# A change to a kernel

A Trainium2 kernel in raw Bass. Each change is traced through the code before it is run; then its result is given, and at the end why.

## The inputs

From the reference program:

~~~python
D_MODEL = 1024
BATCH = 1
SEQ = 256
DEPTH = 2
GRID_W = 64
CTX_LEN = 256
N_MIXERS = 2
Q_BLOCK = 128
NORM_EPS = 1e-6
ROPE_THETA = 10000.0
N_MOD = 6
MLA_HEADS = 8
MLA_Q_RANK = 384
MLA_KV_RANK = 256
MLA_NOPE_DIM = 128
MLA_ROPE_DIM = 64
MLA_V_DIM = 128
GQA_HEADS = 8
GQA_KV_HEADS = 2
GQA_GROUP = GQA_HEADS // GQA_KV_HEADS
GQA_HEAD_DIM = 128
PEER_HEADS = 8
PEER_N_KEYS = 128
PEER_N_EXPERTS = PEER_N_KEYS * PEER_N_KEYS
PEER_KEY_DIM = 256
PEER_HALF_DIM = PEER_KEY_DIM // 2
PEER_TOPK = 16
PEER_CHUNK = 128
kernel_name = 'hybrid_mla_gqa_peer_dit'
_drawn_inputs = setup_inputs
def setup_inputs(seed: int = 0) -> dict:
    key = jax.random.key(seed)
    ks = jax.random.split(key, 64)
    counter = [0]
    def nrm(shape, scale):
        k = ks[counter[0]]
        counter[0] += 1
        return jax.random.normal(k, shape, jnp.float32) * scale
    def gain(n):
        return 1.0 + nrm((n,), 0.02)
    d = D_MODEL
    inp = {
        'x': nrm((BATCH, SEQ, d), 1.0),
        'c': nrm((BATCH, d), 1.0),
        'ctx': nrm((BATCH, CTX_LEN, d), 1.0),
        'c_ctx': nrm((d,), 1.0),
    }
    for i in range(DEPTH):
        pre = 'l%d_' % i
        inp[pre + 'ada_w'] = nrm((d, N_MOD * d), 0.5 * d ** -0.5)
        inp[pre + 'ada_b'] = nrm((N_MOD * d,), 0.01)
        inp[pre + 'norm_mix'] = gain(d)
        inp[pre + 'norm_ffn'] = gain(d)
        if i % N_MIXERS == 0:
            inp[pre + 'mla_w_in'] = nrm((d, MLA_Q_RANK + MLA_KV_RANK + MLA_ROPE_DIM), d ** -0.5)
            inp[pre + 'mla_q_norm'] = gain(MLA_Q_RANK)
            inp[pre + 'mla_w_uq'] = nrm((MLA_Q_RANK, MLA_HEADS * (MLA_NOPE_DIM + MLA_ROPE_DIM)), MLA_Q_RANK ** -0.5)
            inp[pre + 'mla_kv_norm'] = gain(MLA_KV_RANK)
            inp[pre + 'mla_w_ukv'] = nrm((MLA_KV_RANK, MLA_HEADS * (MLA_NOPE_DIM + MLA_V_DIM)), MLA_KV_RANK ** -0.5)
            inp[pre + 'mla_w_o'] = nrm((MLA_HEADS * MLA_V_DIM, d), (MLA_HEADS * MLA_V_DIM) ** -0.5)
        else:
            inp[pre + 'gqa_w_qkv'] = nrm((d, (GQA_HEADS + 2 * GQA_KV_HEADS) * GQA_HEAD_DIM), d ** -0.5)
            inp[pre + 'gqa_q_norm'] = gain(GQA_HEAD_DIM)
            inp[pre + 'gqa_k_norm'] = gain(GQA_HEAD_DIM)
            inp[pre + 'gqa_w_o'] = nrm((GQA_HEADS * GQA_HEAD_DIM, d), (GQA_HEADS * GQA_HEAD_DIM) ** -0.5)
        inp[pre + 'peer_w_query'] = nrm((d, PEER_HEADS * PEER_KEY_DIM), d ** -0.5)
        inp[pre + 'peer_k1'] = nrm((PEER_HEADS, PEER_N_KEYS, PEER_HALF_DIM), PEER_HALF_DIM ** -0.5)
        inp[pre + 'peer_k2'] = nrm((PEER_HEADS, PEER_N_KEYS, PEER_HALF_DIM), PEER_HALF_DIM ** -0.5)
        inp[pre + 'peer_u'] = nrm((PEER_N_EXPERTS, d), d ** -0.5)
        inp[pre + 'peer_v'] = nrm((PEER_N_EXPERTS, d), 1.0)
    inp['norm_out'] = gain(d)
    return inp
def setup_inputs(seed=0):
    import zlib
    import numpy as np
    out = dict(_drawn_inputs(seed))
    spreads = {}
    factors = {'l0_norm_mix': 4.983,
     'l0_mla_q_norm': 7.521,
     'l0_mla_kv_norm': 4.278,
     'l1_ada_b': 2.704,
     'l1_norm_mix': 8.0,
     'l1_gqa_q_norm': 8.0,
     'l1_gqa_k_norm': 8.0,
     'norm_out': 7.697,
     'l1_norm_ffn': 6.757}
    for name, (base, spread) in spreads.items():
        noise = np.random.default_rng([zlib.crc32(name.encode()), seed]).standard_normal(out[name].shape)
        drawn = base * np.exp(spread * noise) if base else spread * noise
        out[name] = __import__('jax').numpy.asarray(drawn.astype(out[name].dtype))
    for name, factor in factors.items():
        out[name] = (out[name] * factor).astype(out[name].dtype)
    return out
~~~

## The kernel

This version passes the check below. Parts that the changes do not touch are left out, as marked.

~~~python
import math
from contextlib import ExitStack
import numpy as np
import concourse.bass as bass
from concourse import mybir
F32, BF16, U32, I32 = mybir.dt.float32, mybir.dt.bfloat16, mybir.dt.uint32, mybir.dt.int32
ALU = mybir.AluOpType
ACT = mybir.ActivationFunctionType
AX = mybir.AxisListType
P = 128
D = 1024
KD = D // P
CTX, SEQ = 256, 256
TOK = CTX + SEQ
NC = TOK // P
CC = CTX // P
# ... lines 17 to 24 left out
TOPK = 16
MODW = 6 * D
LAYERS = 2
SH_A, SC_A, G_A, SH_F, SC_F, G_F = range(6)
LAT, CON = 0, 1
# ... lines 30 to 32 left out
RING = TOPK
IN_ROWS = 15
Q = 32
# ... lines 36 to 42 stand in the diff
SLOTS = UNITS * TOPK
GATE_AT, FFN_AT = (8 * TOPK - 4, 20 * TOPK, 40 * TOPK - 4), 11 * TOPK + 4
GQK = 1.0 / math.sqrt(P)
# ... lines 46 to 49 left out
def kind(c):
    return CON if c < CC else LAT
# ... lines 52 to 58 left out
class Turns:
# ... lines 60 to 62 left out
    def run(self, position):
        while self.due is not None and self.due <= position:
            self.due = next(self.program, None)
class Kernel:
# ... lines 67 to 69 left out
    def sem(self, name):
        self.names += 1
        handle = self.nc.alloc_semaphore(name=f"{name}_{self.names}")
        self.phase_sems.append(handle)
        return handle
# ... lines 75 to 84 left out
    def build(self):
        nc = self.nc
        with ExitStack() as ctx:
# ... lines 88 to 95 left out
            self.arena = sb("arena", [P, RING * 2 * D])
            self.aux = sb("aux", [P, 7296])
# ... lines 98 to 103 left out
    def ada_columns(self, vector, i):
        return vector[:, i * ADA:(i + 1) * ADA].rearrange("k (s n) -> s k n", s=NQ)
    def ada_load_rows(self, layer, i, rows, eng, loaded):
        bias = self.ada_columns(self.dram["ada_b"][layer:layer + 1, :], i)
        for s in range(NQ):
            eng.dma_start(rows[s * Q:s * Q + 2], bias[s].broadcast_to([2, 512])).then_inc(loaded, 16)
    def ada_load_gains(self, layer, pieces, gains, eng, loaded):
        for s in pieces:
            eng.dma_start(gains[s * Q:s * Q + 2], self.dram["gains"][layer, s:s + 1, :].broadcast_to([2, 512])).then_inc(loaded, 16)
    def ada_store(self, layer, i, rows, eng, stored):
        dst = self.ada_columns(self.modd[:, layer * MODW:(layer + 1) * MODW], i)
        for s in range(NQ):
            eng.dma_start(dst[s], rows[s * Q:s * Q + 2]).then_inc(stored, 16)
    def ada_products(self, bank, k, weights, cs):
        for s in range(NQ):
# ... lines 119 to 124 stand in the diff
        v = self.view
        A, X, S = self.arena, self.aux, self.small
        self.w_in = [v(A, 14336 + i * KD * HALF, KD, HALF) for i in range(2)]
# ... lines 128 to 133 left out
        self.w_o_first = v(A, 0, H, D)
# ... lines 135 to 145 left out
        self.qk = X[:, 4992:6528]
        self.rope_cols = X[:, 6528:6784]
        self.rope_rows = v(X, 6784, 2, 2 * ROPE)
        self.cs, self.cs_late = v(X, 3584, KD, Q), v(X, 4992, KD, Q)
        self.gcol = v(S, 0, 5)
        self.ident2 = S[:, 8:72]
        self.iota = S[:, 72:88]
        self.iota_i = v(S, 88, TOPK, dtype=I32)
        self.idx = v(S, 104, 4, TOPK, dtype=I32)
        self.gate = v(S, 168, 4, TOPK)
        self.a = v(S, 232, 2, TOPK)
        self.w = v(S, 264, 2, TOPK)
        self.stat = [v(S, 296 + 4 * i, NC) for i in range(4)]
        self.an_stat = [v(S, 312 + 8 * i, NC, 2) for i in range(4)]
        self.soft = [S[:, 344 + 16 * i:360 + 16 * i] for i in range(4)]
        self.top = S[:, 408:424]
        self.pos = v(S, 424, TOPK, dtype=U32)
        self.posi = v(S, 440, 2, TOPK, dtype=U32)
        self.sel = v(S, 472, 2, TOPK)
        self.indf = v(S, 504, 2, TOPK)
# ... lines 166 to 171 stand in the diff
        self.gkT, self.gV = v(A, 24576, GKV, TOK), v(A, 25600, NC, GKV * P)
        self.w_kv = v(A, 27648, KD, 512)
        self.probs_g, self.pT_g = v(A, 27648, 2, TOK), v(A, 28672, 2, TOK)
# ... lines 175 to 177 left out
        self.M1, self.M0 = S[:, 312:344], S[:, 576:640]
        self.mod_rows1, self.gain_g = qk[0:32, 1024:1152], v(qk, 1152, 2, P)
        self.rope_g = v(X, 6528, 2, 2 * P)
        self.k_temps = [v(hc, at, GKV, P) for at in (0, 256, 512)]
        self.q_temps = [v(qk, at, 4, P) for at in (0, 512, 1024)]
        self.tables = v(hc, D, 4, 2 * P)
        self.o_g, self.o_late = v(hc, 0, 2, P), v(hc, 0, H, P)
        self.wq_third, self.keys_third = [v(A, 29696, KD, P), v(qk, 0, KD, P)], v(qk, 1024, 2, NKEY)
        self.ffn_rows1 = [self.x[:, 0, :], self.x[:, 1, :], A[:, 26624:27648]]
        self.out_gain = self.x[:, 0, :]
        self.psq, self.pvar, self.pstd, self.prstd = (v(S, 576 + 32 * i, 8, 4) for i in range(4))
    def mod_row(self, layer, kd, seg):
        at = layer * MODW + seg * D
        return self.modd[kd:kd + 1, at:at + D].broadcast_to([P, D])
    def mod_line(self, layer, kd, seg):
        at = layer * MODW + seg * D
        return self.modd[kd:kd + 1, at:at + D]
    def w_query_tiles(self, layer, j):
        return self.dram["w_query"][layer, j].rearrange("p (k n) -> p k n", k=KD)
    def keys_of_job(self, layer, hd):
        return self.dram["keys"][layer, hd].rearrange("p (a n) -> p a n", a=2)
# ... lines 199 to 205 stand in the diff
            elif FIRST * TOPK <= n < FIRST * TOPK + len(start):
                pos = start[n - FIRST * TOPK]
            else:
                pos = min(self.usable(n), key=lambda p: (holder.get(p, -1), p))
            self.turn.append(1 + self.place.count(pos))
            self.place.append(pos)
            self.freed_by.append(holder.get(pos))
            holder[pos] = n
# ... lines 214 to 221 left out
    def trunk(self):
        nc, d, v, sem = self.nc, self.dram, self.view, self.sem
        self.places()
        self.ring_places()
        x, h, hT_at, bank, ident = self.x, self.h, self.hT_at, self.bank, self.ident
        cT, V, head_w = self.cT, self.V, self.head_w
        in_arena = v(self.arena, 0, 15, 2 * D)
# ... lines 229 to 235 stand in the diff
        qk_ctx = [[self.qk[:, 768 * i + 256 * j:768 * i + 256 * j + 256] for j in range(3)] for i in range(2)]
        probs_ctx, pT_ctx = v(self.aux, 3840, CC, CTX), v(self.aux, 4352, CC, CTX)
        next1 = [self.hT[0][:, :, P * i:P * i + P] for i in range(2)]
        wq_next, keys_next = [v(self.hT_lat_flat, KD * P * i, KD, P) for i in range(2)], v(self.aux, 4352, 2, NKEY)
        qn_lat, qr_lat = [self.qk[:, 512 * i:512 * i + 256] for i in range(2)], [self.qk[:, 512 * i + 256:512 * i + 512] for i in range(2)]
        kn_lat = self.qk[:, 1024:1536]
# ... lines 242 to 248 left out
        Q_BANK, S_BANK = bank[4], bank[5]
        scale = 1.0 / math.sqrt(NOPE + ROPE)
        steps = LAYERS * ADA_ROUNDS * KD
# ... lines 252 to 273 stand in the diff
        rstd0_done, m_done, m0_copied, x_lat_loaded, nt_moved = (sem(n) for n in ("rstd0_done", "m_done", "m0_copied", "x_lat_loaded", "nt_moved"))
        w_in_loaded = [sem(f"w_in_loaded{i}") for i in range(2)]
        small_loaded, w_uv_loaded, rope_lat_loaded = (sem(n) for n in ("small_loaded", "w_uv_loaded", "rope_lat_loaded"))
        w_o_loaded = [sem(f"w_o_loaded{i}") for i in range(2)]
        head_loaded = [sem(f"head_loaded{i}") for i in range(6)]
        part_loaded = [sem(f"part_loaded{i}") for i in range(4)]
        sq_done, mean_done, sqrt_done, h_ready, nt_done, nt_copied = (
            sem(n) for n in ("sq_done", "mean_done", "sqrt_done", "h_ready", "nt_done", "nt_copied"))
        a_done, asq_done, amean_done, asqrt_done, rstd_done, an_scaled, kr_done, an_read, at_done, at_copied, v_done, v_copied = (
            sem(n) for n in ("a_done", "asq_done", "amean_done", "asqrt_done", "rstd_done", "an_scaled", "kr_done", "an_read", "at_done", "at_copied", "v_done", "v_copied"))
        qp_done, kp_done, qn_copied, qr_copied, kn_copied, s_done, mx_done, exp_done, p_ready, pt_done, pt_copied, pv_done, o_copied = (
            sem(n) for n in ("qp_done", "kp_done", "qn_copied", "qr_copied", "kn_copied", "s_done", "mx_done", "softmax_exp_done", "p_ready", "pt_done", "pt_copied", "pv_done", "o_copied"))
        y_done, added, fsq_done, fmean_done, fsqrt_done, hf_ready, ft_done, ft_copied = (
            sem(n) for n in ("y_done", "added", "fsq_done", "fmean_done", "fsqrt_done", "hf_ready", "ft_done", "ft_copied"))
        wq_loaded, next_loaded, evac_done = [sem(f"wq_loaded{i}") for i in range(2)], sem("next_loaded"), sem("evac_done")
        keys_loaded, q_done, q_copied, sc_done, tops_done, later_copied, later_done = (
            sem(n) for n in ("keys_loaded", "q_done", "q_copied", "sc_done", "tops_done", "later_copied", "later_done"))
        iota_done, token, idx_ready, top_ready, gate_done = (sem(n) for n in ("iota_done", "token", "idx_ready", "top_ready", "gate_done"))
        gathered = [sem(f"gathered{i}") for i in range(16)]
        slots_free, dots_done, gelu_done, gate_ready, gid_done, diag_ready, acc_free = (
            sem(n) for n in ("slots_free", "dots_done", "gelu_done", "gate_ready", "gid_done", "diag_ready", "acc_free"))
        chain, warmed, part_used, acc_copied, closed = sem("chain"), sem("warmed"), sem("part_used"), sem("acc_copied"), sem("closed")
        kv_loaded, gqa_loaded, rows1_loaded = (
            sem(n) for n in ("kv_loaded", "gqa_loaded", "rows1_loaded"))
        w_q_loaded, w_o1_loaded = [sem(f"w_q_loaded{i}") for i in range(2)], [sem(f"w_o1_loaded{i}") for i in range(2)]
        m1_copied, line_landed, rows_spread = sem("m1_copied"), sem("line_landed"), sem("rows_spread")
        zsq_done, zmean_done, zsqrt_done, zrstd_done, z_ready, zt_done, zt_copied = (
            sem(n) for n in ("zsq_done", "zmean_done", "zsqrt_done", "zrstd_done", "z_ready", "zt_done", "zt_copied"))
        raw_done, psq_done, pmean_done, psqrt_done, raw_read, turned, ptr_done, ptr_copied, gv_copied = (
            sem(n) for n in ("raw_done", "psq_done", "pmean_done", "psqrt_done", "raw_read", "turned", "ptr_done", "ptr_copied", "gv_copied"))
        gy_done = sem("gy_done")
        out_ready, out_stored = sem("out_ready"), sem("out_stored")
# ... lines 306 to 363 left out
        with nc.Block() as block:
            @block.sync
# ... lines 366 to 373 stand in the diff
                    sp.dma_start(head_w[b], d["w_head"][hd]).then_inc(head_loaded[b], 16)
                def job(j):
# ... lines 376 to 383 left out
                for n in range(2):
                    ada(n)
                sp.dma_start(x[:, 0:CC], d["tokens"][:, 0:CC]).then_inc(x_ctx_loaded, 16)
                sp.dma_start(ident[:], d["ident"]).then_inc(ident_loaded, 16)
                for n in range(2, 8):
                    ada(n)
# ... lines 390 to 394 left out
                for n in range(8, 10):
                    ada(n)
# ... lines 397 to 400 left out
                for n in range(10, 14):
                    ada(n)
                head(2, False)
                head(3, False)
                for n in range(14, 32):
                    if n == 15:
                        sp.wait_ge(nt_done, 2 * CC)
                    ada(n)
# ... lines 409 to 439 stand in the diff
                for j in range(2, 7):
                    job(j)
# ... lines 442 to 449 left out
                sp.dma_start(self.gate_f[0:1], self.mod_line(0, CON, G_F)).then_inc(line_landed, 16)
# ... lines 451 to 460 left out
                for i, seg in enumerate((G_A, SC_F, SH_F)):
                    sp.dma_start(self.ffn_rows[0:1, i], self.mod_line(0, LAT, seg)).then_inc(line_landed, 16)
# ... lines 463 to 466 left out
                for kd in range(2):
                    sp.dma_start(self.mod_rows1[16 * kd:16 * kd + 16, :], self.modd[kd, MODW:MODW + 2 * D].rearrange("(r n) -> r n", n=P)).then_inc(gqa_loaded, 16)
                sp.dma_start(self.gain_g, d["gain_g"].broadcast_to([P, 2 * P]).rearrange("p (a b) -> p a b", a=2)).then_inc(gqa_loaded, 16)
                sp.dma_start(self.rope_g, d["rope_g"][:, CC:]).then_inc(gqa_loaded, 16)
                for j in range(8, 2 * H):
                    job(j)
                    if j == 12:
                        sp.wait_ge(evac_done, 2)
                        sp.wait_ge(rows_spread, 4)
                        sp.dma_start(self.gate_f[0:1], self.mod_line(0, LAT, G_F)).then_inc(line_landed, 16)
                late = FIRST * TOPK - 2
                sp.wait_ge(gathered[self.place[late]], 16 * self.turn[late])
# ... lines 479 to 482 left out
                for i, seg in enumerate((G_A, SC_F)):
                    sp.dma_start(self.ffn_rows1[i], self.mod_row(1, LAT, seg)).then_inc(rows1_loaded, 16)
# ... lines 485 to 493 left out
                sp.dma_start(self.ffn_rows1[2], self.mod_row(1, LAT, SH_F)).then_inc(rows1_loaded, 16)
# ... lines 495 to 507 left out
                sp.dma_start(self.gate_f[0:1], self.mod_line(1, LAT, G_F)).then_inc(line_landed, 16)
# ... lines 509 to 513 left out
            def _(pool):
                nc.gpsimd.iota(self.iota_i, pattern=[[1, TOPK]], base=0, channel_multiplier=0).then_inc(iota_done, 1)
                pool.wait_ge(cs_zero, 4)
                self.ada_load_rows(0, 0, rows[0], pool, rows_loaded[0])
                self.ada_load_gains(0, range(NQ), gains, pool, gains_loaded)
                self.ada_load_rows(0, 1, rows[1], pool, rows_loaded[1])
                def store_rows(r):
                    pool.wait_ge(rows_done, r + 1)
                    self.ada_store(*ROUNDS[r], rows_of(r), pool, stored)
                    if r == len(ROUNDS) - 1:
                        return
                    if r == 2:
                        self.ada_load_gains(1, range(NQ), gains, pool, gains_loaded)
# ... lines 527 to 536 stand in the diff
                        pool.dma_start(self.gate_f, self.mod_row(0, CON, SH_F)).then_inc(ctx_rows_loaded, 16)
                def spread(tile, count):
                    pool.wait_ge(line_landed, 16 * count)
# ... lines 540 to 547 stand in the diff
                    if n == FFN_AT:
                        for i in range(3):
                            spread(self.ffn_rows[:, i], 4)
# ... lines 551 to 556 left out
                    if n == 7:
                        store_rows(len(ROUNDS) - 1)
# ... lines 559 to 561 left out
                    pos, prior = self.place[n], self.freed_by[n]
                    if pos == 11 and prior is not None and n >= 64 and prior < 64:
                        pool.wait_ge(hf_ready, NC)
                    elif prior is not None and n >= FIRST * TOPK and prior < FIRST * TOPK and pos in (10, 11, 7, 8):
                        pool.wait_ge(raw_done, 9)
                    elif prior is not None and n >= FIRST * TOPK and prior < FIRST * TOPK and pos in (2, 3, 4, 5):
                        pool.wait_ge(gy_done, H + 2)
                    elif prior is not None:
                        pool.wait_ge(slots_free, prior // 2 + 1)
                    elif pos == 14:
                        pool.wait_ge(q_done, 4 * H + 4)
                    elif pos == IN_ROWS:
                        pool.wait_ge(nt_done, 2 * NC)
                    elif pos == 11:
                        pool.wait_ge(hf_ready, CC)
                    elif pos >= 12:
                        pool.wait_ge(hf_ready, NC + CC)
# ... lines 579 to 585 stand in the diff
                        pool.wait_ge(a_done, 2 * NC)
                    else:
                        pool.wait_ge(hf_ready, NC)
                    pool.sem_inc(token, 1)
                    nc.gpsimd.indirect_dma_start(
                        out=slot_at(pos), out_offset=None, in_=d["uv"][unit // FIRST],
                        in_offset=bass.IndirectOffsetOnAxis(ap=self.idx[:, unit % 4, k:k + 1], axis=0)).then_inc(gathered[pos], 16)
            @block.tensor
            def _(pe):
                def ada(n):
                    pe.wait_ge(ada_loaded[ada_place(n)], 16 * ada_turn(n))
# ... lines 597 to 602 stand in the diff
                def transposes(c, src, banks, done):
                    for q in range(2):
                        for k in range(4):
# ... lines 606 to 647 left out
                def first_query(e, c, layer=0):
                    if c or e:
                        pe.wait_ge(q_copied, 18 * layer + 2 * c + e + (c and layer))
                    for side in range(2):
                        if c == 0:
                            pe.wait_ge(next_loaded, 48 + 48 * layer) if e else pe.wait_ge(wq_loaded[side], 16 + 240 * layer)
# ... lines 654 to 686 left out
                pe.wait_ge(silu_done, 1)
# ... lines 688 to 761 left out
                def out_head(c, hd, banks):
                    pe.wait_ge(o_copied, hd + 1)
                    pe.wait_ge(w_o_loaded[hd // 4], 32)
                    for n in range(2):
                        last = nc.tensor.matmul(banks[n][:], hT_at(hd, c * P, P), self.w_o_first[:, hd, n * 512:(n + 1) * 512], start=(hd == 0), stop=(hd == H - 1))
# ... lines 767 to 771 left out
                for u in range(H + 2):
# ... lines 773 to 777 left out
                        ctx_transposes(u - 1)
                    if u >= 2:
                        ctx_values(u - 2)
# ... lines 781 to 812 stand in the diff
                    transposes(2, h, (bank[6], bank[7]), nt_done)
                    yield 3
                    pe.wait_ge(h_ready, 4)
# ... lines 816 to 1108 left out
                def combine(n, g):
                    for half in range(2):
                        k = g * GRP + 2 * half
                        s = n * TOPK + k
                        if n % H == 0 and k == 0:
# ... lines 1114 to 1116 left out
                            elif n == 0:
                                pe.wait_ge(bank_taken, LAYERS * ADA_ROUNDS)
                        first = n % H == 0 and k == 0
# ... lines 1120 to 1184 left out
            def _(act):
                act.dma_start(self.c_cols, d["c_cols"]).then_inc(c_loaded, 16)
                act.wait_ge(c_loaded, 16)
                act.wait_ge(cs_zero, 1)
                nc.scalar.activation(self.cs[:, :, 0:2], self.c_cols, ACT.Silu).then_inc(silu_done, 1)
# ... lines 1190 to 1209 left out
                def first_rows(kd, stage):
                    cs = slice(CC * kd, CC * kd + CC)
                    if stage == 0:
                        act.wait_ge((x_ctx_loaded, x_lat_loaded)[kd], 16)
                        for c in range(CC * kd, CC * kd + CC):
                            squares(c, sq_done)
                    if stage == 1:
                        act.wait_ge(mean_done, kd + 1)
                        nc.scalar.activation(std[:, cs], var[:, cs], ACT.Sqrt).then_inc(sqrt_done, 1)
                    if stage == 2:
                        act.wait_ge(rstd0_done, kd + 1)
# ... lines 1221 to 1270 left out
                nc.scalar.copy(self.cs_late, self.cs).then_inc(silu_done, 1)
# ... lines 1272 to 1278 left out
                def first_queries(e, c, layer=0):
                    act.wait_ge(q_done, 32 * layer + 2 * c + e + 1 + 2 * (c and layer))
# ... lines 1281 to 1296 left out
                def copy_later(layer):
                    act.wait_ge(sc_done, 20 if layer else 4)
                    nc.scalar.copy(self.later_scores[:, 2], scored[:, :, 1, :]).then_inc(later_copied, 1)
                def copy_first_later(layer):
                    act.wait_ge(sc_done, 21 if layer else 3)
# ... lines 1302 to 1353 left out
                act.wait_ge(rows_done, LAYERS * ADA_ROUNDS - 1)
# ... lines 1355 to 1359 left out
                act.wait_ge(stored, 16 * NQ * (LAYERS * ADA_ROUNDS - 1))
# ... lines 1361 to 1366 left out
                def lat():
# ... lines 1368 to 1372 left out
                    for c, at in ((2, 7), (3, 13)):
# ... lines 1374 to 1376 left out
                        else:
                            act.wait_ge(stored, 16 * NQ * LAYERS * ADA_ROUNDS)
# ... lines 1379 to 1623 left out
                for n in range(UNITS):
# ... lines 1625 to 1628 left out
                    for g in range(NG):
# ... lines 1630 to 1660 left out
                        elif j is not None and g == 2:
# ... lines 1662 to 1669 left out
            def _(dve):
                count = [0]
                def link(ins):
                    count[0] += 1
                    ins.then_inc(chain, 1)
# ... lines 1675 to 1682 stand in the diff
                        ins.then_inc(bank_taken, 1)
                        dve.wait_ge(bank_taken, r + 1)
                        dve.sem_inc(rows_done, 1)
# ... lines 1686 to 1696 stand in the diff
                    nc.vector.tensor_tensor(hc, hc, shift_row, ALU.add).then_inc(ready, 1)
                def an_mean(c):
                    dve.wait_ge(asq_done, 2 * c + 2)
                    for j, width in enumerate((QR, KVR)):
                        nc.vector.tensor_scalar(avar[:, c, j:j + 1], assq[:, c, j:j + 1], 1.0 / width, EPS, ALU.mult, ALU.add).then_inc(amean_done, 1)
                def an_rope(c, an, b, rope, kr):
                    dve.wait_ge(a_done, a_count(c, 1))
                    dst = an[:, QR + KVR:QR + KVR + ROPE]
                    link(nc.vector.tensor_tensor(kr[:, 0, :], b[:, KVR:KVR + ROPE], rope[:, 0:ROPE], ALU.mult))
                    link(nc.vector.tensor_tensor(kr[:, 1, :], b[:, KVR + ROPE:KVR + 2 * ROPE], rope[:, ROPE:2 * ROPE], ALU.mult))
                    link(nc.vector.tensor_tensor(dst, kr[:, 0, :], kr[:, 1, :], ALU.add))
# ... lines 1708 to 1711 left out
                def an_finish(c):
                    dve.wait_ge(an_scaled, 2 * c + 2)
                    dve.sem_inc(an_read, 1)
# ... lines 1715 to 1720 stand in the diff
                    cs = slice(CC * kd, CC * kd + CC)
                    dve.wait_ge(sq_done, CC * kd + CC)
                    nc.vector.tensor_scalar(var[:, cs], ssq[:, cs], 1.0 / D, EPS, ALU.mult, ALU.add).then_inc(mean_done, 1)
                def first_rstd(kd):
                    cs = slice(CC * kd, CC * kd + CC)
                    dve.wait_ge(sqrt_done, kd + 1)
                    nc.vector.reciprocal(rstd[:, cs], std[:, cs]).then_inc(rstd0_done, 1)
# ... lines 1728 to 1730 left out
                link(nc.vector.tensor_tensor(self.ident2, ident[:, 0:64], ident[:, 64:P], ALU.add))
                ada_rows(0)
# ... lines 1733 to 1736 left out
                for c, b in ((0, bank[6]), (1, bank[4])):
                    for k in range(4, KD):
                        dve.wait_ge(nt_done, 2 * c + 2)
                        nc.vector.tensor_scalar(hT_at(k, c * P, P), b[:, k % 4 * P:k % 4 * P + P],
                                                first_column(c, 1, k), first_column(c, 0, k), ALU.mult, ALU.add).then_inc(nt_moved, 1)
# ... lines 1742 to 1747 left out
                for c in range(CC):
                    for j in range(6):
                        dve.wait_ge(at_done, 2 * c + j // 3 + 1)
                        src, dst = bank[5 + j // 3][:, (j % 3) * P:(j % 3 + 1) * P], cT[:, j, c * P:(c + 1) * P]
                        if j < 5:
                            nc.vector.tensor_scalar(dst, src, self.gcol[:, j:j + 1], None, ALU.mult).then_inc(at_copied, 1)
                        else:
                            nc.vector.tensor_copy(dst, src).then_inc(at_copied, 1)
                def rotate(dst, b, hd):
                    dve.wait_ge(qn_copied, hd + 1)
                    nc.vector.tensor_tensor(dst, b[:, 256:512], self.rope_cols, ALU.mult).then_inc(qr_copied, 1)
                def ctx_maxima(u):
# ... lines 1760 to 1762 left out
                    nc.vector.tensor_scalar(nbias[:, at], nmax[:, at], scale, None, ALU.mult).then_inc(mx_done, 1)
                def normalise(hd, probs, width):
# ... lines 1765 to 1767 left out
                    nc.vector.tensor_tensor(probs, probs, rinv[:, i:i + 2].unsqueeze(2).broadcast_to([P, 2, width]), ALU.mult).then_inc(p_ready, 1)
# ... lines 1769 to 1772 left out
                for u in range(H + 2):
                    if 1 <= u <= H:
                        normalise(u - 1, probs_ctx, CTX)
# ... lines 1776 to 1782 stand in the diff
                            dve.wait_ge(s_done, u)
# ... lines 1784 to 1790 stand in the diff
                    link(nc.vector.tensor_tensor(b[:], b[:], gate_row[:, 512 * n:512 * n + 512], ALU.mult))
                    link(nc.vector.tensor_tensor(xs, xs, b[:], ALU.add))
                def add_mix(c, banks, gate_row, done, waits):
# ... lines 1794 to 1796 left out
                def ffn_rstd(c, i=None):
                    i = c if i is None else i
                    dve.wait_ge(fsq_done, i + 1)
                    nc.vector.tensor_scalar(var[:, c:c + 1], ssq[:, c:c + 1], 1.0 / D, EPS, ALU.mult, ALU.add).then_inc(fmean_done, 1)
# ... lines 1801 to 1836 left out
                def choose_first(m):
# ... lines 1838 to 1844 left out
                    for half in range(2):
# ... lines 1846 to 1855 left out
                        link(nc.vector.tensor_reduce(self.sel[:, :, js], self.OH8, AX.X, ALU.add))
                        link(nc.vector.scalar_tensor_tensor(out=self.idx[:, m % 4, js], in0=self.sel[:, 0, js], scalar=float(NKEY), in1=self.sel[:, 1, js],
                                                            op0=ALU.mult, op1=ALU.add))
                        dve.sem_inc(idx_ready, 1)
                    link(nc.vector.tensor_scalar(self.nb, self.top[:, 0:1], -1.0, None, ALU.mult))
                    dve.sem_inc(top_ready, 1)
                def finish_gates(m):
                    dve.wait_ge(gate_done, m + 1)
                    link(nc.vector.reciprocal(self.er, self.es))
                    link(nc.vector.tensor_scalar(self.gate[:, m % 4, :], self.gate[:, m % 4, :], self.er, None, ALU.mult))
                    dve.sem_inc(gate_ready, 1)
                def dots(n, g, ks):
                    for o in ks:
# ... lines 1869 to 1872 left out
                        last = nc.vector.tensor_tensor_reduce(
                            out=slot_at(at)[:, 0:D], in0=slot_at(at)[:, 0:D], in1=h[:, c * D:(c + 1) * D], scale=1.0, scalar=0.0,
                            op0=ALU.mult, op1=ALU.add, accum_out=self.a[:, n % 2, k:k + 1])
                        if o == GRP - 1 or o == GRP - 2 and closes(n, g):
                            last.then_inc(dots_done, 1)
                dve.wait_ge(ctx_rows_loaded, 48)
                add_mix(0, (bank[4], bank[7]), self.mix_rows[:, 0], y_done, (1, 2))
# ... lines 1880 to 1893 stand in the diff
                ffn_rstd(1)
                norm_rows(1, self.mix_rows[:, 1], self.gate_f, hf_ready)
                def add_output(e, stage, other):
                    c = ORDER[e]
                    for m in range(2):
# ... lines 1899 to 1901 left out
                        link(nc.vector.tensor_tensor(part[0:64], bank[m][64:P, :], even[0:64], ALU.add))
                        link(nc.vector.tensor_tensor(part[64:P], bank[2 + m][0:64, :], even[64:P], ALU.add))
# ... lines 1904 to 1906 left out
                    link(nc.vector.tensor_tensor(stage, stage, self.gate_f, ALU.mult))
                    link(nc.vector.tensor_tensor(x[:, c, :], x[:, c, :], stage, ALU.add))
                    dve.sem_inc(evac_done, 1)
                def z_mean(i, c):
                    dve.wait_ge(zsq_done, i + 1)
                    nc.vector.tensor_scalar(var[:, c:c + 1], ssq[:, c:c + 1], 1.0 / D, EPS, ALU.mult, ALU.add).then_inc(zmean_done, 1)
# ... lines 1913 to 1915 left out
                def z_copies(c, ks):
                    for k in ks:
                        dve.wait_ge(zt_done, 2 * c + k // 4 + 1)
                        nc.vector.tensor_scalar(hT_at(k, MIX_TO[c], P), bank[6 + k // 4][:, k % 4 * P:k % 4 * P + P],
                                                layer_column(c, 1, k), layer_column(c, 0, k), ALU.mult, ALU.add).then_inc(zt_copied, 1)
                def raw_mean(i):
                    heads = raw_of(i)[2]
                    dve.wait_ge(psq_done, i + 1)
                    nc.vector.tensor_scalar(self.pvar[:, i, 0:heads], self.psq[:, i, 0:heads], 1.0 / P, EPS, ALU.mult, ALU.add).then_inc(pmean_done, 1)
# ... lines 1925 to 1931 left out
                def raw_turn(i):
# ... lines 1933 to 1936 left out
                    if c < CC:
                        nc.vector.tensor_tensor(n3, n1, self.gain_g[:, 1, :].unsqueeze(1).broadcast_to([P, heads, P]), ALU.mult).then_inc(turned, 1)
# ... lines 1939 to 1945 left out
                    nc.vector.tensor_tensor(n3, n3, n2, ALU.add).then_inc(turned, 1)
                def rope_tables_with_gains(c):
                    for keys in range(2):
                        table, gain = self.tables[:, 2 * c + keys, :], self.gain_g[:, keys, :]
# ... lines 1950 to 1954 left out
                def g_maxima(u):
# ... lines 1956 to 1958 left out
                    nc.vector.tensor_scalar(nbias[:, u:u + 1], nmax[:, u:u + 1], GQK, None, ALU.mult).then_inc(mx_done, 1)
                def g_normalise(u):
                    dve.wait_ge(exp_done, 4 * H + u + 1)
                    link(nc.vector.reciprocal(rinv[:, u:u + 1], rsum[:, u:u + 1]))
                    nc.vector.tensor_scalar(self.probs_g[:, u % 2, :], self.probs_g[:, u % 2, :], rinv[:, u:u + 1], None, ALU.mult).then_inc(p_ready, 1)
# ... lines 1964 to 1975 left out
                def out_rows(i, c):
# ... lines 1977 to 1981 left out
                    for at, width in ((0, D),) if i == NC else ((0, D // 2), (D // 2, D // 2)):
                        nc.vector.scalar_tensor_tensor(out=h[:, c * D + at:c * D + at + width], in0=x[:, c, at:at + width], scalar=rstd[:, c:c + 1],
                                                       in1=self.out_gain[:, at:at + width], op0=ALU.mult, op1=ALU.mult).then_inc(out_ready, 1)
# ... lines 1985 to 2028 left out
                def lat():
# ... lines 2030 to 2039 left out
                    def maxima(hd):
# ... lines 2041 to 2044 left out
                        nc.vector.tensor_scalar(nbias[:, 2 * hd:2 * hd + 2], nmax[:, 2 * hd:2 * hd + 2], scale, None, ALU.mult).then_inc(mx_done, 1)
# ... lines 2046 to 2176 left out
def rope_tables(rot):
    rows = SEQ // 64
# ... lines 2179 to 2187 left out
def kernel(**inputs):
# ... lines 2189 to 2193 left out
    def by_head(w):
        rows, heads, n = w.shape
# ... lines 2196 to 2218 left out
        "w_o0": tiles(g["l0_mla_w_o"]),
# ... lines 2220 to 2232 left out
    dram = {k: nc.dram_tensor(f"in_{k}", a.shape, mybir.dt.from_np(a.dtype), kind="ExternalInput").ap() for k, a in arrays.items()}
# ... lines 2234 to 2238 left out
~~~

## The check

Each version is built for the chip and then run in the instruction-level simulator with its race detector on. The run must end, and the outputs must be finite and agree with the reference within bounds. A version can fail by a data race, a semaphore race, a deadlock, NaN or inf, wrong values, a read of memory that it has not written, or a refusal by the build. The simulator fills memory that was never written with NaN and refuses most reads of bytes that still belong to an earlier tile.

## Change 1, to the kernel above

~~~diff
--- before.py
+++ after.py
@@ -36,7 +36,8 @@
 NQ = P // Q
 ADA = NQ * 512
 ADA_ROUNDS = MODW // ADA
-ROUNDS = ((0, 0), (0, 1), (0, 2), (1, 0), (1, 2), (1, 1))
+ROUNDS = ((0, 0), (0, 1), (0, 2), (1, 2), (1, 1), (1, 0))
+SUMMED = (3, 4)
 FIRST = H * NC
 ORDER = (0, 1, 2, 3, 2, 3)
 UNITS = H * len(ORDER)
@@ -119,6 +120,10 @@
             last = self.nc.tensor.matmul(bank[s * Q:(s + 1) * Q, :], cs[:, k, :], weights[:, 2 * s:2 * s + 2, :],
                                          start=(k == 0), stop=(k == KD - 1))
         return last
+    def ada_total(self, bank, weighted, pick):
+        for s in range(NQ):
+            last = self.nc.tensor.matmul(bank[s * Q:s * Q + 2, :], pick, weighted[:, 2 * s:2 * s + 2, :], start=True, stop=True)
+        return last
     def ada_weights(self, layer, i, k):
         return self.dram["ada"][layer, i * KD + k]
     def places(self):
@@ -166,6 +171,7 @@
         self.nb, self.es, self.er = S[:, 536:537], S[:, 538:539], S[:, 540:541]
         self.c_cols = v(S, 544, KD, 2)
         self.warm = S[:, 560:561]
+        self.lat_pick = S[:, 562:564]
         self.gid = v(X, 7040, GRP, 64)
         self.OH8 = v(X, 7040, 2 * 8, TOPK).rearrange("p (a b) n -> p a b n", a=2)
         qk, hc = self.qk, self.h
@@ -199,7 +205,7 @@
     def ring_places(self):
         self.place, self.freed_by, self.turn, holder = [], [], [], {}
         start = (9, 6, 0, 1, 10, 11, 7, 8) * 2 + (9, 6, 0, 1, 2, 3, 4, 5, 12, 13, 14)
-        first = (6, 0, 1, 2, 3, 5, 4, 6, 0, 1, 2, 11)
+        first = (6, 0, 1, 2, 3, 4, 5, 6, 0, 1, 2, 11)
         for n in range(SLOTS):
             if n < len(first):
                 pos = first[n]
@@ -229,7 +235,7 @@
         ada_slots = [v(self.arena, i * ADA, KD, 256) for i in range(6)] + [self.hT[1], v(self.arena, 20480, KD, 256), v(self.h, 0, KD, 256)]
         rows = [self.aux[:, 6784:7296], self.aux[:, 0:512]]
         rows_late = self.qk[:, 512:1024]
-        gains = self.aux[:, 2816:3328]
+        gains, gains_late = self.aux[:, 2816:3328], self.qk[:, 1024:1536]
         rope_rows_ctx = v(self.aux, 3328, CC, 2 * ROPE)
         an_ctx, kr_ctx, junk_ctx = v(self.aux, 512, 2, 2 * HALF), v(self.aux, 2048, 2, ROPE), self.aux[:, 2176:2816]
         an_lat, junk_lat, kr_lat = self.qk[:, 0:768], self.qk[:, 768:1408], v(self.qk, 1408, 2, ROPE)
@@ -252,22 +258,28 @@
         self.modd = nc.dram_tensor("mod_rows", (2, LAYERS * MODW), F32, kind="Internal").ap()
         M1, M0 = self.M1, self.M0
         def ada_place(n):
-            if n < 40:
-                return n % 8 if n < 32 else 4 + n % 4
-            return (4, 5, 6, 4, 5, 4, 5, 4)[n - 40]
+            if n < 24:
+                return n % 8
+            return (4, 5, 6, 7, 5, 6, 7, 6, 5, 7, 6, 4, 6, 4, 6, 4, 4, 5, 4, 5, 4, 5, 4, 5)[n - 24]
         def ada_slot(n):
             return ada_slots[8 if n > 7 and ada_place(n) == 7 else ada_place(n)]
         def ada_last_use(n):
             return max((m for m in range(n) if ada_place(m) == ada_place(n)), default=None)
-        ADA_AFTER = (range(14, 16), range(16, 20), range(20, 24), range(24, 27), range(27, 30), range(30, 32), range(32, 34), range(34, 36),
-                     range(36, 38), range(38, 40))
+        def ada_count(n):
+            return n + 1 if n < KD * SUMMED[0] else n + 1 - (KD - 1) * len(SUMMED)
+        def summed(n):
+            return n // KD in SUMMED
+        ADA_AFTER = (range(14, 16), range(16, 20), range(20, 24))
+        SUMS_AT = {4: (24, 25), 5: (26, 27), 6: (28, 29), 7: (30, 31), 8: (32, 33), 9: (34,)}
         OUT_AFTER = {6: (0, 1), 7: (2, 3), 8: (4, 5), 9: (6,)}
+        ROW_BUFFER, ROW_TURN = (0, 1, 0, 0, 1, 1), (1, 1, 2, 3, 2, 3)
         def rows_of(r):
-            return rows_late if r == len(ROUNDS) - 1 else rows[r % 2]
+            return rows_late if r == len(ROUNDS) - 1 else rows[ROW_BUFFER[r]]
         def ada_turn(n):
             return sum(1 for m in range(n + 1) if ada_place(m) == ada_place(n))
         ident_loaded, x_ctx_loaded, c_loaded, silu_done, cs_zero, ada_used, gains_loaded, bank_taken, rows_done, stored = (
             sem(n) for n in ("ident_loaded", "x_ctx_loaded", "c_loaded", "silu_done", "cs_zero", "ada_used", "gains_loaded", "bank_taken", "rows_done", "stored"))
+        ada_summed = sem("ada_summed")
         ada_loaded = [sem(f"ada_loaded{i}") for i in range(8)]
         rows_loaded = [sem(f"bias_loaded{i}") for i in range(2)]
         ctx_rows_loaded = sem("ctx_rows_loaded")
@@ -366,8 +378,10 @@
             def _(sp):
                 def ada(n):
                     last = ada_last_use(n)
-                    if last is not None:
-                        sp.wait_ge(ada_used, last + 1)
+                    if last is not None and summed(last) and last % KD:
+                        sp.wait_ge(ada_summed, last - KD * SUMMED[0] + 1)
+                    elif last is not None:
+                        sp.wait_ge(ada_used, ada_count(last + KD - 1 if summed(last) else last))
                     sp.dma_start(ada_slot(n), self.ada_weights(*ROUNDS[n // KD], n % KD).rearrange("p (a b) -> p a b", a=KD)).then_inc(ada_loaded[ada_place(n)], 16)
                 def head(hd, lat):
                     b = head_buffer(hd, lat)
@@ -409,31 +423,29 @@
                     if n >= 20 and n % 3 == 2 and (n - 20) // 3 + 4 < H:
                         sp.wait_ge(kp_done, (n - 20) // 3 + 1)
                         head((n - 20) // 3 + 4, False)
-                for i in range(4):
-                    sp.wait_ge(ada_used, 25 + i)
-                    sp.dma_start(self.w_o_first[:, 2 * i:2 * i + 2, :], d["w_o0"][:, 2 * i:2 * i + 2, :]).then_inc(w_o_loaded[i // 2], 16)
-                    ada(32 + i)
+                    if n >= 24 and n % 2:
+                        i = (n - 24) // 2
+                        sp.wait_ge(ada_used, 17 + i)
+                        sp.dma_start(self.w_o_first[:, 2 * i:2 * i + 2, :], d["w_o0"][:, 2 * i:2 * i + 2, :]).then_inc(w_o_loaded[i // 2], 16)
                 sp.wait_ge(at_done, 2 * CC)
                 sp.wait_ge(asq_done, 2 * CC)
                 job(0)
-                for n in range(36, 40):
+                for n in range(32, 38):
                     ada(n)
                 sp.wait_ge(kp_done, 7)
                 head(0, True)
                 sp.wait_ge(kp_done, 8)
                 head(1, True)
-                for n in range(40, 43):
-                    ada(n)
                 sp.wait_ge(qr_copied, H)
                 sp.dma_start(self.rope_cols, d["rope_cols"][:, CTX:]).then_inc(rope_lat_loaded, 16)
                 sp.wait_ge(pv_done, H)
                 sp.dma_start(keys_next, self.keys_of_job(0, 1)).then_inc(next_loaded, 16)
-                for n in range(43, 45):
+                for n in range(38, 40):
                     ada(n)
-                sp.wait_ge(ada_used, 43)
+                sp.wait_ge(ada_summed, 15)
                 for side in range(2):
                     sp.dma_start(wq_next[side], self.w_query_tiles(0, 2 + side)).then_inc(next_loaded, 16)
-                for n in range(45, steps):
+                for n in range(40, steps):
                     ada(n)
                 sp.wait_ge(stored, 16 * NQ * LAYERS * ADA_ROUNDS)
                 sp.dma_start(self.rope_rows, d["rope_rows"][:, CC:]).then_inc(rope_lat_loaded, 16)
@@ -527,10 +539,11 @@
                     pool.wait_ge(stored, 16 * NQ * (r + 1))
                     if r == 0:
                         pool.wait_ge(m_done, 1)
-                    if r + 2 < len(ROUNDS) - 1:
-                        self.ada_load_rows(*ROUNDS[r + 2], rows[r % 2], pool, rows_loaded[r % 2])
+                    follows = (2, 4, 3, None, 5)[r]
+                    if follows:
+                        self.ada_load_rows(*ROUNDS[follows], rows_of(follows), pool, rows_loaded[ROW_BUFFER[follows]])
                     if r == len(ROUNDS) - 2:
-                        self.ada_load_rows(*ROUNDS[r + 1], rows_late, pool, rows_loaded[1])
+                        self.ada_load_gains(1, (2, 3), gains_late, pool, gains_loaded)
                     if r == 2:
                         pool.dma_start(self.mix_rows[:, 0], self.mod_row(0, CON, G_A)).then_inc(ctx_rows_loaded, 16)
                         pool.dma_start(self.mix_rows[:, 1], self.mod_row(0, CON, SC_F)).then_inc(ctx_rows_loaded, 16)
@@ -540,8 +553,9 @@
                     nc.gpsimd.partition_broadcast(tile, tile[0:1]).then_inc(rows_spread, 1)
                 for r in range(len(ROUNDS) - 1):
                     store_rows(r)
-                pool.wait_ge(iota_done, 1)
-                nc.gpsimd.partition_broadcast(self.iota_i, self.iota_i[0:1]).then_inc(iota_done, 1)
+                    if r == 2:
+                        pool.wait_ge(iota_done, 1)
+                        nc.gpsimd.partition_broadcast(self.iota_i, self.iota_i[0:1]).then_inc(iota_done, 1)
                 for n in range(SLOTS):
                     if n == GATE_AT[0]:
                         spread(self.gate_f, 1)
@@ -579,7 +593,7 @@
                     elif pos < 4:
                         pool.wait_ge(y_done, 3 + pos)
                     elif pos < 6:
-                        pool.wait_ge(ada_used, max(m for m in range(steps) if ada_place(m) == pos) + 1)
+                        pool.wait_ge(ada_used, ada_count(max(m for m in range(steps) if ada_place(m) == pos)))
                     elif pos == 6:
                         pool.wait_ge(kp_done, H)
                     elif pos < 10:
@@ -597,6 +611,12 @@
                     if n % KD == 0 and n:
                         pe.wait_ge(bank_taken, n // KD)
                     self.ada_products(bank[0], n % KD, ada_slot(n), self.cs if n < 40 else self.cs_late).then_inc(ada_used, 1)
+                def ada_sum(r):
+                    pe.wait_ge(cs_zero, 6)
+                    pe.wait_ge(bank_taken, r)
+                    pe.wait_ge(ada_loaded[ada_place(KD * r)], 16 * ada_turn(KD * r))
+                    pe.wait_ge(ada_summed, KD * (r - SUMMED[0] + 1))
+                    self.ada_total(bank[0], ada_slot(KD * r), self.lat_pick).then_inc(ada_used, 1)
                 def rehearse(b, count):
                     for _ in range(count):
                         nc.tensor.matmul(b[:, 0:P], ident[:], ident[:], start=True, stop=True)
@@ -781,32 +801,34 @@
                     if u in OUT_AFTER:
                         for hd in OUT_AFTER[u]:
                             out_head(0, hd, (bank[4], bank[7]))
-                    for n in ADA_AFTER[u]:
+                    for n in ADA_AFTER[u] if u < len(ADA_AFTER) else ():
                         ada(n)
+                    if u == 8:
+                        ada_sum(3)
                 out_head(0, H - 1, (bank[4], bank[7]))
-                pe.wait_ge(silu_done, 2)
-                for n in range(40, 43):
-                    ada(n)
                 pe.wait_ge(hf_ready, 1)
                 transposes(0, h, (bank[6], bank[7]), ft_done)
                 pe.wait_ge(ft_copied, 2)
                 first_query(0, 0)
+                ada_sum(4)
                 pe.wait_ge(keys_loaded, 16)
                 pe.wait_ge(q_copied, 1)
                 score(0, self.keys).then_inc(sc_done, 1)
-                for n in range(43, 45):
+                pe.wait_ge(silu_done, 2)
+                for n in range(40, 42):
                     ada(n)
                 for hd in range(4):
                     out_head(1, hd, (bank[6], bank[7]))
                 first_query(1, 0)
-                for n in range(45, 47):
+                for n in range(42, 44):
                     ada(n)
                 for hd in range(4, H):
                     out_head(1, hd, (bank[6], bank[7]))
                 pe.wait_ge(q_copied, 2)
                 pe.wait_ge(tops_done, 1)
                 score(1, keys_next).then_inc(sc_done, 1)
-                ada(47)
+                for n in range(44, steps):
+                    ada(n)
                 def lat():
                     yield 1
                     pe.wait_ge(h_ready, 3)
@@ -1675,8 +1697,8 @@
                     dve.wait_ge(chain, count[0])
                 def ada_rows(r):
                     at = rows_of(r)
-                    dve.wait_ge(rows_loaded[r % 2], 16 * NQ * (r // 2 + 1))
-                    dve.wait_ge(ada_used, KD * (r + 1))
+                    dve.wait_ge(rows_loaded[ROW_BUFFER[r]], 16 * NQ * ROW_TURN[r])
+                    dve.wait_ge(ada_used, ada_count(KD * r + KD - 1))
                     layer, i = ROUNDS[r]
                     ins = nc.vector.tensor_tensor(at, at, bank[0][:], ALU.add)
                     if i == 1:
@@ -1686,11 +1708,21 @@
                         return
                     ins.then_inc(bank_taken, 1)
                     dve.wait_ge(bank_taken, r + 1)
-                    dve.wait_ge(gains_loaded, 16 * NQ * (layer + 1))
+                    late = r == len(ROUNDS) - 1
+                    dve.wait_ge(gains_loaded, 16 * (NQ * (layer + 1) + 2 * late))
                     first = ((SC_A, None, SC_F)[i] * D - i * ADA) // 512 * Q
                     part = at[first:first + 2 * Q]
-                    gain = gains[(2 * Q if i == 0 else 0):(4 * Q if i == 0 else 2 * Q)]
+                    gain = (gains_late if late else gains)[(2 * Q if i == 0 else 0):(4 * Q if i == 0 else 2 * Q)]
                     nc.vector.scalar_tensor_tensor(out=part, in0=part, scalar=1.0, in1=gain, op0=ALU.add, op1=ALU.mult).then_inc(rows_done, 1)
+                def ada_weighted(n):
+                    k, total, weights = n % KD, ada_slot(n - n % KD), ada_slot(n)
+                    dve.wait_ge(ada_loaded[ada_place(n)], 16 * ada_turn(n))
+                    if k == 0:
+                        nc.vector.tensor_scalar(total, weights, self.cs[:, k, LAT:LAT + 1], None, ALU.mult).then_inc(ada_summed, 1)
+                        return
+                    dve.wait_ge(ada_summed, n - KD * SUMMED[0])
+                    nc.vector.scalar_tensor_tensor(out=total, in0=weights, scalar=self.cs[:, k, LAT:LAT + 1], in1=total,
+                                                   op0=ALU.mult, op1=ALU.add).then_inc(ada_summed, 1)
                 def norm_rows(c, scale_row, shift_row, ready):
                     hc = h[:, c * D:(c + 1) * D]
                     link(nc.vector.scalar_tensor_tensor(out=hc, in0=x[:, c, :], scalar=rstd[:, c:c + 1], in1=scale_row, op0=ALU.mult, op1=ALU.mult))
@@ -1715,6 +1747,8 @@
                 nc.vector.memset(self.cs, 0.0).then_inc(cs_zero, 1)
                 for tile in (rows[0], gains, rows[1]):
                     nc.vector.memset(tile, 0.0).then_inc(cs_zero, 1)
+                for kd, value in ((LAT, 1.0), (CON, 0.0)):
+                    nc.vector.memset(self.lat_pick[:, kd:kd + 1], value).then_inc(cs_zero, 1)
                 dve.wait_ge(iota_done, 1)
                 link(nc.vector.tensor_copy(self.iota, self.iota_i))
                 def first_mean(kd):
@@ -1776,7 +1810,7 @@
                     if u < H:
                         ctx_maxima(u)
                     for r in range(1, LAYERS * ADA_ROUNDS - 2):
-                        if u == (0, 1, 3, 6)[r]:
+                        if u == (0, 1, 3, 9)[r]:
                             ada_rows(r)
                     if u + 1 < H:
                         if u:
@@ -1784,7 +1818,8 @@
                         rotate(qk_ctx[(u + 1) % 2][1], bank[1], u + 1)
                     if u >= 2:
                         ctx_out(u - 2)
-                ada_rows(LAYERS * ADA_ROUNDS - 2)
+                    for n in SUMS_AT.get(u, ()):
+                        ada_weighted(n)
                 def add_half(c, n, b, gate_row, done, value):
                     dve.wait_ge(done, value)
                     xs = x[:, c, 512 * n:512 * n + 512]
@@ -1880,14 +1915,18 @@
                 ffn_rstd(0)
                 norm_rows(0, self.mix_rows[:, 1], self.gate_f, hf_ready)
                 first_mean(1)
+                for n in range(35, 40):
+                    ada_weighted(n)
+                ada_rows(4)
                 dve.wait_ge(sc_done, 1)
                 for side in range(2):
                     tops_now(0, side, 0)
                 dve.sem_inc(tops_done, 1)
-                dve.wait_ge(stored, 16 * NQ * (LAYERS * ADA_ROUNDS - 1))
+                dve.wait_ge(stored, 16 * NQ * (LAYERS * ADA_ROUNDS - 2))
                 choose_first(0)
                 first_rstd(1)
                 finish_gates(0)
+                dve.wait_ge(stored, 16 * NQ * (LAYERS * ADA_ROUNDS - 1))
                 dots(0, 0, range(GRP))
                 ada_rows(LAYERS * ADA_ROUNDS - 1)
                 add_mix(1, (bank[6], bank[7]), self.mix_rows[:, 0], y_done, (6, 6))
~~~

### Trace

1. The diff, hunk by hunk.
- `ROUNDS` is reordered to (0,0),(0,1),(0,2),(1,2),(1,1),(1,0), and `SUMMED = (3, 4)` is new.
- `ada_total` adds matmuls with a 2-column `pick` into 2 rows per quadrant of a bank.
- `lat_pick` takes `S[:, 562:564]`.
- `first` swaps ring positions 5 and 4.
- `gains_late` takes `qk[:, 1024:1536]`.
- `ada_place`, `ada_count`, `summed`, `SUMS_AT`, `ROW_BUFFER`, `ROW_TURN` and semaphore `ada_summed` are new or altered.
- SP: `ada` waits on `ada_summed` or on `ada_count`; the loads of n = 32..35 and 38..44 and of `w_o0` move.
- Pool: row loads follow `(2, 4, 3, None, 5)`, late gains are loaded, the iota broadcast moves, and the pos<6 wait is recounted.
- PE: `ada_sum(r)` on bank[0], called at u = 8 and after `first_query(0, 0)`; rounds 3 and 4 lose their products.
- DVE: `ada_rows` waits are recounted, `ada_weighted` is added, memsets fill `lat_pick`, and `ada_rows(3)` is called at u = 9.

2. Geometry. KD = 8 and `steps` = 48, so round r covers n = 8r..8r+7. Rounds 3 and 4 (n = 24..39) are now summed on DVE and contracted by one `ada_sum` each. Increments of `ada_used` come only from PE: 24 for rounds 0 to 2, one for round 3 (25), one for round 4 (26), eight for round 5 (27..34).

3. `ada_count(n)` should turn n into that running count: `n + 1 if n < KD * SUMMED[0] else n + 1 - (KD - 1) * len(SUMMED)`.
- n = 23 gives 24, right.
- n = 39 gives 40 - 14 = 26, right.
- n = 40 gives 27, and n = 47 gives 34, both right.
- n = 31 gives 32 - 14 = 18. The sum of round 3 is increment 25, so this value is 7 short: both rounds' savings are subtracted after only one round.
Who calls it with 31? `ada_rows(3)` through `KD * r + KD - 1`, and SP's `ada` when `last` is 24.

4. `ada_rows(3)` on DVE. Its waits are `rows_loaded[0]` >= 64 * 3 and `ada_used` >= 18. The second is met by the eighteenth product, in round 2. `ada_rows(2)` earlier on the same queue already waited for 24, so it adds nothing. The next instruction reads `bank[0][:]` in `tensor_tensor(at, at, bank[0][:], ALU.add)`.

5. Does another wait order PE's `ada_sum(3)` before that read? PE at u = 8 runs `ctx_transposes(7)`, `ctx_values(6)`, out heads, and only then `ada_sum(3)`. DVE at u = 8 ends with `ctx_out(6)` and `ada_weighted(32)`, `ada_weighted(33)`. `ctx_out`'s lines are left out, but the result of head 6 comes from `ctx_values(6)`, which stands before the sum on PE. At u = 9 DVE skips `normalise` (u <= H fails) and `ctx_maxima` (u < H fails), then calls `ada_rows(3)` directly; `ctx_out(7)` and `ada_weighted(34)` follow it.
`ada_weighted(32)` waits for `ada_loaded`, and `(33)` for `ada_loaded` and `ada_summed`. Their loads by SP depend on `ada_summed` >= 5 and >= 7, not on the sum. The row wait depends on the store of round 2. None of the printed waits depends on `ada_sum(3)`.

6. In the other direction, `ada_sum(3)` waits `bank_taken` >= 3, the end of round 2, and `ada_summed` >= 8, made by `ada_weighted(31)` at u = 7. Neither needs `ada_rows(3)`. So PE's write of bank[0] and DVE's read of bank[0] are unordered, at the same quadrants. The Trainium skill's PSUM page says TensorE and VectorE must not touch one bank and quadrant at once, and asks for a semaphore guard by bank. Here no guard is left.

7. The second caller. `ada_place` from n = 24 reads 4,5,6,7,5,6,7,6,5,7,6,4,... so n = 24 has place 4, the running total of round 3, and n = 35 is the next user. In `ada(35)`, `last` is 24, `last % KD` is 0, so the wait is `ada_used` >= `ada_count(31)` = 18. The preceding `ada(34)` has last = 31 and waits `ada_summed` >= 8, so the total is complete. PE's read of it in `ada_total(bank[0], ada_slot(24), ...)` is not waited for. The DMA of n = 35 may overwrite the operand while PE reads it, or before. This is a second unordered pair, on SBUF.

8. Does any deadlock stand before these points? SP loads: n = 24 needs place 4 last = 20, `ada_used` >= 21, met at PE u = 2. n = 28 (place 5, last 25) needs `ada_summed` >= 2, from DVE u = 4. n = 29 needs 3 and n = 30 needs 4, from u = 5. n = 31 (last 29) needs 6, from u = 6. Each is earlier on DVE than the consumer at u = 6 or 7. `w_o0` waits are 17..20, below 24. No cycle appears. `ada_sum(3)` needs `cs_zero` >= 6: 1 + 3 + 2 memsets make 6.

9. Later counts. `ada_sum(4)` needs `bank_taken` 4 and `ada_summed` 16. `ada_rows(4)` needs 26, correct. n = 37 (place 4, last 35) needs `ada_summed` 12, n = 36 (last 34) needs 11, and n = 41 (place 5, last 32) needs 26: all right. Pool's pos 4 and 5 use n = 46 and 47, giving 33 and 34, right.

10. Row buffers: loads into rows[0] are rounds 0, 2, 3 (turns 1, 2, 3); into the counter of index 1, rounds 1, 4, 5 (turns 1, 2, 3). They match `ROW_TURN`. Gains: 64, then 128, then 160 after the two late pieces, matching `16 * (NQ * (layer + 1) + 2 * late)`.

11. `ada_total` operands: `pick` is [128, 2], moving is 2 x 256 = 512 columns, and outputs start at partitions 0, 32, 64, 96, at most one bank. These are legal. `start=True` on 2 rows leaves other rows of the quadrant holding the former products, finite and unused. `self.cs` reaches DVE through `ada_rows(0)`, which waits for PE products that follow `silu_done`.

12. Ranking. The missing order in steps 4 to 6 and 7 follows from the constant 18 on every schedule, so a race detector should see it even if the timing happens to be favourable. The SBUF overwrite by n = 35 may be met before or after the PSUM pair, but both are data races. Wrong layer-1 feed-forward modulation values would only be a consequence. The forecast is a data race.

Verdict before the run: it fails with a data race (chance of passing: 4 in 100).

### Result

The version failed with a data race.

~~~text
RaceCondition: Single-core race (core 0)
READ(arena) without proper synchronization with prior op WRITE(arena) that updates ada_loaded4_16 to 80, but this READ only waited on ada_loaded4_16 >= 64. The prior op is SDMA packets on HWDGE queue of SP (qSPDynamicHW) engines 0,1,2,3,4,5,6,7,8,9,10,11,12,13,14,15 (#59 on engine 0).
Prior Instruction I-150 :  SP DMACopy wait:S[ada_used_6]>=18 out=[dt.float32@arena_set+8192:[[32768, 128], [1, 2048]]] in=[dt.float32@in_ada_set+9175040:[[2048, 128], [1, 2048]]] queue=qSPDynamicHW mode=Copy oob_is_err=True cce_op=AluOpType.bypass single_packet=False ant_dge_precooked=True  update:S[ada_loaded4_16]+=16
Current Instruction I-4885 :  PE Matmult wait:S[ada_summed_11]>=8 out=[dt.float32@bank0_set:[[512, 2], [1, 512]]] in=[dt.float32@arena_set+8192:[[32768, 128], [1, 512]], dt.float32@small_set+562:[[704, 128], [1, 2]]] start_tensor_calc=True stop_tensor_calc=True tile_size=(128, 32) tile_position=(0, 0) 
~~~

## Trying a fix

Steps 3 and 7 found it: I-150 is `ada(35)`, whose `ada_used_6` >= 18 should be 25; I-4885 is `ada_total` of round 3, waiting `ada_loaded4_16` >= 64. `ada_count` must subtract seven per round already summed, which also mends the `bank[0]` wait of `ada_rows(3)`.

~~~diff
--- before.py
+++ after.py
@@ -267,5 +267,5 @@
             return max((m for m in range(n) if ada_place(m) == ada_place(n)), default=None)
         def ada_count(n):
-            return n + 1 if n < KD * SUMMED[0] else n + 1 - (KD - 1) * len(SUMMED)
+            return n + 1 - (KD - 1) * sum(1 for r in SUMMED if n >= KD * r + KD - 1)
         def summed(n):
             return n // KD in SUMMED
~~~

The count becomes 25 for n = 31 and stays 26 for 39 and 27 to 34 for 40 to 47, so the load of n = 35 and `ada_rows(3)` both follow `ada_sum(3)`. That sum needs only `ada_summed` 8, from u = 7, so no cycle shows in the printed lines. The remaining risk is a second fault hidden so far, such as the longer life of `self.cs` or the place of `gains_late` against left-out lines. A pass is likelier than not. Chance of passing: 70 in 100.

The patched version passed the check.

The run confirms the count of 25 for the simulator's check; the patched version was not run on a chip. The patch cures the fault, orders no more than it must, and gives up only the unsafe early load of n = 35 and the unsafe early read of `bank[0]` by `ada_rows(3)`. The forecast's "needs only `ada_summed` 8" is false: `ada_sum(3)` also waits for `cs_zero` 6, `bank_taken` 3 and the load. Its named risks guess at left-out lines. Waiting for 25 directly in `ada(35)` and `ada_rows(3)` would also mend it.

## Why change 1 failed

The rule is that a load over bytes that another engine's instruction reads must be ordered after the last such reader; the code and the message show the pair that lacks this order. Before the change each slot's load waited for `last + 1` products, and `ada_rows` waited for `KD * (r + 1)`, 32 for round 3.

A chip could be harmed too: no printed wait holds the DMA of n = 35 back until PE has read the total. `ada_rows(3)` may read the bank during or before the sum; the PSUM page makes that overlap a collision error (not run).

The trace in hindsight. The forecast of a data race was right. Steps 3 and 7 decided it, and both hold. The result settles step 12's open order: the SBUF pair is what the checker reported first. The PSUM pair of steps 4 to 6 was not reported, and the patched version lacks it, because `ada_rows(3)` then waits for the sum. Step 5 leaned partly on `ctx_out`, whose lines are left out; the SBUF finding does not depend on it.

To carry over. When some rounds of a shared counter shrink to one increment, evaluate the index-to-count function at the end of each shrunken round, not only after the last one, and check every wait that uses it against the increment it must follow.
